# A change to a kernel

A Trainium2 kernel in Tile for eight cores. Each change is traced through the code before it is run; then its result is given, and at the end why.

## The inputs

From the reference program:

~~~python
D_MODEL = 1024
BATCH = 1
SEQ = 256
DEPTH = 1
CHUNK = 64
EPS = 1e-6
GDN_HEADS = 8
GDN_DK = 128
GDN_DV = 128
GDN_QK = GDN_HEADS * GDN_DK
GDN_V = GDN_HEADS * GDN_DV
CONV_W = 4
RWKV_HEAD = 64
RWKV_WIDTH = D_MODEL
RWKV_HEADS = RWKV_WIDTH // RWKV_HEAD
DECAY_LORA = 64
AAA_LORA = 64
GATE_LORA = 128
RWKV_GN_EPS = 64e-5
GDN_QKV_COLS = 2 * GDN_QK + GDN_V
RWKV_COLS = 3 * RWKV_WIDTH + DECAY_LORA + AAA_LORA + GATE_LORA
IN_WIDTHS = (GDN_QKV_COLS, GDN_V, GDN_HEADS, GDN_HEADS, RWKV_COLS, D_MODEL, D_MODEL)
N_IN_COLS = GDN_QKV_COLS + GDN_V + 2 * GDN_HEADS + RWKV_COLS + 2 * D_MODEL
N_EXPERTS = 32
TOP_K = 4
D_FF = D_MODEL
SWIGLU_ALPHA = 1.702
SWIGLU_LIMIT = 7.0
MOE_BLOCK = 128
kernel_name = "hybrid_gdn_rwkv7_moe_block"
~~~

The reference program's inputs, by name, type and shape, before any split over the cores:

~~~text
x: bfloat16 [1, 256, 1024]
norm_mix: bfloat16 [1, 1024]
w_in: bfloat16 [1, 1024, 9488]
gdn_conv: bfloat16 [1, 4, 3072]
gdn_A_log: bfloat16 [1, 8]
gdn_dt_bias: bfloat16 [1, 8]
gdn_norm: bfloat16 [1, 128]
rwkv_mu: bfloat16 [1, 3328]
rwkv_w0: bfloat16 [1, 1024]
rwkv_w2: bfloat16 [1, 64, 1024]
rwkv_a0: bfloat16 [1, 1024]
rwkv_a2: bfloat16 [1, 64, 1024]
rwkv_g2: bfloat16 [1, 128, 1024]
rwkv_k_k: bfloat16 [1, 1024]
rwkv_k_a: bfloat16 [1, 1024]
rwkv_r_k: bfloat16 [1, 16, 64]
rwkv_ln_w: bfloat16 [1, 1024]
rwkv_ln_b: bfloat16 [1, 1024]
proj_a: bfloat16 [1, 1024, 1024]
proj_b: bfloat16 [1, 1024, 1024]
w_out: bfloat16 [1, 1024, 1024]
norm_ffn: bfloat16 [1, 1024]
router_w: bfloat16 [1, 1024, 32]
router_b: bfloat16 [1, 32]
w_gate_up: bfloat16 [1, 32, 1024, 2048]
b_gate_up: bfloat16 [1, 32, 2048]
w_down: bfloat16 [1, 32, 1024, 1024]
b_down: bfloat16 [1, 32, 1024]
norm_final: bfloat16 [1024]
~~~

## The kernel

This version passes the check below. Parts that the changes do not touch are left out, as marked.

~~~python
import numpy as np
import ml_dtypes
from concourse import mybir
import concourse.bass as bass
AF = mybir.ActivationFunctionType
ALU = mybir.AluOpType
AX = mybir.AxisListType
bf = mybir.dt.bfloat16
f32 = mybir.dt.float32
f16 = mybir.dt.float16
E8 = ("core_a", "core_b", "hbm")
P = 128
LAM = float(np.exp(-0.5))
CAP = 64
GROUP = [list(range(8))]
def input_shard_spec():
    last = (None, E8)
    return {
        "gdn_A_log": last, "gdn_dt_bias": last,
        "rwkv_w0": last, "rwkv_a0": last, "rwkv_k_k": last, "rwkv_k_a": last,
        "rwkv_ln_w": last, "rwkv_ln_b": last,
        "rwkv_r_k": (None, E8, None),
# ... lines 23 to 28 left out
def _consts():
# ... lines 30 to 44 left out
    iota = np.tile(np.arange(P)[None, :], (P, 1)) * 1.0
# ... lines 46 to 50 left out
    return persist_b, persist_f, mix_b, mix_f, own.astype(np.float32)
def dbg(name, ap):
    pass
def kernel(tc, ins, outs):
    nc = tc.nc
    V, A, G, PE, SP = nc.vector, nc.scalar, nc.gpsimd, nc.tensor, nc.sync
# ... lines 57 to 63 left out
    spid = SP.partition_id()
# ... lines 65 to 67 left out
        tc.sbuf_pool(name="wres", bufs=1) as wres,
        tc.sbuf_pool(name="persist", bufs=1) as per,
        tc.psum_pool(name="ps", bufs=8) as psp,
    ):
        def bank(dtype=f32):
            n = 512 if dtype == f32 else 1024
            return psp.tile([P, n], dtype, tag="ps", name="ps")
        chunks = {}
        queue = []
        def throttled(dst, src):
            i = SP.dma_start(out=dst, in_=src)
            if len(queue) >= 4:
                tc.add_manual_dep(i.ins, queue[-4].ins.name,
                                  mybir.DependencyInfo(mybir.DependencyClass.Sync, mybir.DependencyReason.DATA),
                                  reason="few weight loads in flight")
            queue.append(i)
        def load_g(e, half, pool, tag):
            t = pool.tile([P, 8, 1024], bf, tag=tag, name=f"g{e}{half}")
            for k in range(0, 8):
                throttled(t[:, k], wg[0, e][k * P:(k + 1) * P, half * 1024:(half + 1) * 1024])
            chunks[e, half] = t
        def load_d(e, pool, tag):
            t = pool.tile([P, 8, 1024], bf, tag=tag, name=f"d{e}")
            for k in range(8):
                throttled(t[:, k], wd[0, e][k * P:(k + 1) * P])
            chunks[e, 2] = t
        cpb = per.tile([P, 4 * P], bf, name="cpb")
        cpf = per.tile([P, 3 * P], f32, name="cpf")
        identb, triB, onesB, blk64 = (cpb[:, i * P:(i + 1) * P] for i in range(4))
        identf, blk4, iota = cpf[:, 0:P], cpf[:, P:2 * P], cpf[:, 2 * P:3 * P]
        prm = per.tile([P, 64], f32, name="prm")
        bgu = per.tile([P, 2, 32], f32, name="bgu")
        own = per.tile([P, 1], f32, name="own")
        nfin = per.tile([P, 256], bf, name="nfin")
        rbB = per.tile([P, 32], bf, name="rbB")
        bd = per.tile([4, 1024], bf, name="bd")
        ident16 = per.tile([P, P], f16, name="ident16")
        eps6 = per.tile([P, 1], f32, name="eps6")
        epsg = per.tile([P, 1], f32, name="epsg")
        qsc = per.tile([P, 1], f32, name="qsc")
        V.memset(eps6[:], 1e-6)
        V.memset(epsg[:], 64e-5)
        V.memset(qsc[:], float(-0.5 * np.log(128.0)))
        xsel = per.tile([P, 8, 4 * CAP], bf, name="xsel")
        SgT = per.tile([P, 2, 2, P], bf, name="SgT")
        GT = per.tile([4, 2, P], bf, name="GT")
        mix_cm = tc.sbuf_pool(name="mix", bufs=1)
        mix = mix_cm.__enter__()
        def T1(shape, dtype=f32, name="t", tag=None, bufs=1):
            return mix.tile(shape, dtype, name=name, tag=tag or name, bufs=bufs)
        winp_cm = tc.sbuf_pool(name="winp", bufs=1)
        winp = winp_cm.__enter__()
        win = winp.tile([P, 8, 1424], bf, name="win")
        win_v = ins["w_in"][0].rearrange("(k p) c -> p k c", p=P)
        offs = [4112, 5136, 6160, 0, 1024, 2048, 3072, 7440, 8464]
        mu = ins["rwkv_mu"][0]
        cw = ins["gdn_conv"][0]
        L = SP.dma_start
        xx = per.tile([P, 4, 1024], bf, name="xx", tag="slotA")
        x_sb = xx[:, 0:2]
        xn = xx[:, 2:4].bitcast(f16)
        nmB = T1([P, 1024], bf, "nmB", "rk4")
        rows = T1([64, P], bf, "rows")
        cmb = T1([P, 12 * P], bf, "cmb")
        rwmask = cmb[:, 0:4 * P]
# ... lines 133 to 138 left out
        alog = T1([P, 2], bf, "alog")
        def row(r, nm):
            L(out=rows[r:r + 1], in_=ins[nm][:, :])
        def wslice(n):
            L(out=win[:, :, 256 + n * P:256 + (n + 1) * P], in_=win_v[:, :, bass.ds(spid * P + offs[n], P)])
        for tt in range(2):
            L(out=x_sb[:, tt], in_=ins["x"][0][tt * P:(tt + 1) * P])
        L(out=nmB[:], in_=ins["norm_mix"][0:1, :].to_broadcast([P, 1024]))
        L(out=cpb[:], in_=d_pb[:])
        L(out=win[:, :, 0:256], in_=win_v[:, :, 7184:7440])
        L(out=rows[0:3], in_=mu[0:3072].rearrange("(r c) -> r c", c=1024)[:, bass.ds(spid * P, P)])
        L(out=rows[3:5], in_=mu[3072:3328].rearrange("(r c) -> r c", c=P))
        row(5, "rwkv_w0")
        row(6, "rwkv_a0")
        wslice(1)
        row(7, "rwkv_k_k")
        row(8, "rwkv_k_a")
        L(out=rows[9:10], in_=ins["rwkv_r_k"][0].rearrange("h n -> (h n)").unsqueeze(0))
        wslice(0)
        L(out=wa2[0:64, 0], in_=ins["rwkv_w2"][0])
        L(out=wa2[64:128, 1], in_=ins["rwkv_a2"][0])
        wslice(2)
        for j in range(4):
            L(out=rows[32 + 3 * j:35 + 3 * j],
              in_=cw[j].rearrange("(b c) -> b c", c=1024)[:, bass.ds(spid * P, P)])
            if j == 1:
                wslice(4)
        wslice(3)
        L(out=g2[:], in_=ins["rwkv_g2"][0])
        L(out=rows[45:53], in_=ins["norm_ffn"][0].rearrange("(r c) -> r c", c=P))
        row(44, "gdn_norm")
        wslice(5)
        L(out=rows[53:54], in_=ins["norm_ffn"][:, bass.ds(spid * P, P)])
        row(54, "rwkv_ln_w")
        row(55, "rwkv_ln_b")
        L(out=win[:, :, 1408:1424], in_=win_v[:, :, 4096:4112])
        wslice(6)
        L(out=alog[:, 0:1], in_=ins["gdn_A_log"][0:1, 0:1].to_broadcast([P, 1]))
        L(out=alog[:, 1:2], in_=ins["gdn_dt_bias"][0:1, 0:1].to_broadcast([P, 1]))
        L(out=tri_f[:], in_=d_mf[:])
        wslice(7)
        L(out=cmb[:], in_=d_mb[:])
        wslice(8)
        wpa = T1([P, 2, 8, P], bf, "wpa")
        wo = T1([P, 8, P], bf, "wo")
        xown = T1([P, 2, P], bf, "xown")
        rwb = T1([P, 32], bf, "rwb")
        bgr = T1([32, 256], bf, "bgr")
        nf_src = ins["norm_final"].rearrange("(d c) -> d c", c=256)
        def late_loads():
            L(out=wpa[:, 0], in_=ins["proj_a"][0].rearrange("(k p) c -> p k c", p=P))
            L(out=wpa[:, 1], in_=ins["proj_b"][0].rearrange("(k p) c -> p k c", p=P))
            L(out=wo[:], in_=ins["w_out"][0].rearrange("(k p) c -> p k c", p=P))
            L(out=xown[:], in_=ins["x"][0].rearrange("(t p) c -> p t c", p=P)[:, :, bass.ds(spid * P, P)])
            L(out=cpf[:], in_=d_pf[:])
            L(out=rwb[:], in_=ins["router_w"][0])
# ... lines 195 to 200 left out
        for n in range(7):
# ... lines 202 to 205 left out
            else:
                load_d(n // 3, wres, f"c{n}")
        def col(i):
            return prm[:, i:i + 1]
        G.tensor_copy(out=ident16[:], in_=identb)
        ssx = T1([P, 4], f32, "ssx")
        sqj = xx[:, 2:4]
        for tt in range(2):
            A.activation(out=sqj[:, tt], in_=x_sb[:, tt], func=AF.Square, accum_out=ssx[:, tt:tt + 1])
            A.activation(out=ssx[:, 2 + tt:3 + tt], in_=ssx[:, tt:tt + 1], func=AF.Ln, scale=1.0 / 1024, bias=eps6[:])
            A.activation(out=ssx[:, 2 + tt:3 + tt], in_=ssx[:, 2 + tt:3 + tt], func=AF.Exp, scale=-0.5)
            V.scalar_tensor_tensor(out=xn[:, tt], in0=x_sb[:, tt], scalar=ssx[:, 2 + tt:3 + tt], in1=nmB[:],
                                   op0=ALU.mult, op1=ALU.mult)
        hT = T1([P, 8, 256], f16, "hT", "hT")
        for tt in range(2):
            pst = bank(f16)
            for k in range(8):
                PE.transpose(pst[:, k * P:(k + 1) * P], xn[:, tt, k * P:(k + 1) * P], ident16[:])
            V.tensor_copy(out=hT[:, 0:4, tt * P:(tt + 1) * P], in_=pst[:, 0:512].rearrange("p (k c) -> p k c", c=P))
            A.copy(out=hT[:, 4:8, tt * P:(tt + 1) * P], in_=pst[:, 512:1024].rearrange("p (k c) -> p k c", c=P))
        tp = bank(bf)
        PE.transpose(tp[:, 0:10], rows[0:10], identb[0:10, 0:10])
        V.tensor_copy(out=prm[:, 0:10], in_=tp[:, 0:10])
        V.tensor_scalar(out=prm[:, 10:15], in0=prm[:, 0:5], scalar1=-1.0, scalar2=1.0, op0=ALU.mult, op1=ALU.add)
        V.tensor_scalar(out=prm[:, 15:17], in0=prm[:, 5:7], scalar1=-1.0, scalar2=None, op0=ALU.mult)
        V.tensor_scalar(out=prm[:, 17:18], in0=prm[:, 8:9], scalar1=-1.0, scalar2=1.0, op0=ALU.mult, op1=ALU.add)
        def inproj(c0):
            ps = bank()
            for k in range(8):
                PE.matmul(ps[:, 0:256], win[:, k, c0:c0 + P], hT[:, k, :], start=(k == 0), stop=(k == 7))
            return ps[:, 0:256]
        def sigm(dst, src, bias=None, scale=-1.0, out=None):
            kw = {} if bias is None else {"bias": bias}
            A.activation(out=dst, in_=src, func=AF.Exp, scale=scale, **kw)
            A.activation(out=dst, in_=dst, func=AF.Ln, bias=1.0)
            A.activation(out=dst if out is None else out, in_=dst, func=AF.Exp, scale=-1.0)
        def mix_shift(ps, i, dst):
            shA = T1([P, 257], f32, "shA", "shA", 3)
            G.memset(shA[:, 0:1], 0.0)
            A.activation(out=shA[:, 1:257], in_=ps, func=AF.Copy, scale=col(i))
            V.scalar_tensor_tensor(out=dst, in0=ps, scalar=col(10 + i), in1=shA[:, 0:256], op0=ALU.mult, op1=ALU.add)
        rk4 = T1([P, 5, 256], f32, "rk4")
        rT, kraw, vT, sgw, aa = (rk4[:, i] for i in range(5))
        wa = T1([P, 256], f32, "wa", "q", 4)
        mix_shift(inproj(0), 3, wa[:])
        lo = T1([P, 256], f16, "lo")
        tw = T1([64, 256], f32, "tw", "q", 4)
        sigm(tw[:], wa[0:64], scale=-2.0)
        V.tensor_scalar(out=lo[0:64], in0=tw[:], scalar1=2.0, scalar2=-1.0, op0=ALU.mult, op1=ALU.add)
        V.tensor_copy(out=lo[64:128], in_=wa[64:128])
        xg = T1([P, 256], f32, "xg", "q", 4)
        mix_shift(inproj(128), 4, xg[:])
        sxg = T1([P, 256], f16, "sxg")
        mix_shift(inproj(256 + P), 1, kraw)
        mix_shift(inproj(256), 0, rT)
        psw = bank()
        PE.matmul(psw[:, 0:256], wa2[:, 0], lo[:], start=True, stop=True)
        PE.matmul(psw[:, 256:512], wa2[:, 1], lo[:], start=True, stop=True)
        mix_shift(inproj(256 + 2 * P), 2, vT)
        A.activation(out=sgw, in_=psw[:, 0:256], func=AF.Exp, scale=-1.0, bias=col(15))
        A.activation(out=aa, in_=psw[:, 256:512], func=AF.Exp, scale=-1.0, bias=col(16))
        wsa = rk4[:, 3:5].rearrange("p a t -> p (a t)")
        A.activation(out=wsa, in_=wsa, func=AF.Ln, bias=1.0)
        A.activation(out=wsa, in_=wsa, func=AF.Exp, scale=-1.0)
        onesf = T1([P, P], f32, "onesf")
        G.memset(onesf[:], 1.0)
        PE.transpose(tp[:, 64:88], rows[32:56], identb[32:56, 32:56])
        V.tensor_copy(out=prm[:, 32:56], in_=tp[:, 64:88])
        diag = T1([P, 12, P], bf, "diag")
        for n in (1, 0, 2):
            for j in range(4):
                G.tensor_scalar(out=diag[:, 3 * j + n], in0=identb, scalar1=col(32 + 3 * j + n), scalar2=None, op0=ALU.mult)
        pad = T1([P, 3, 259], f16, "pad")
        G.memset(pad[:, :, 0:3], 0.0)
        for n in (1, 0):
            V.tensor_copy(out=pad[:, n, 3:259], in_=inproj(640 + n * P))
        cs = T1([P, 2, 129], f32, "cs")
        G.memset(cs[:, :, 0:1], 0.0)
# ... lines 284 to 286 left out
        kkr = T1([P, 256], f32, "kkr")
        V.tensor_scalar(out=kkr[:], in0=kraw, scalar1=col(7), scalar2=None, op0=ALU.mult)
        sq = T1([P, 256], bf, "sq", "sq", 2)
        A.activation(out=sq[:], in_=kkr[:], func=AF.Square)
        pk = bank()
        PE.matmul(pk[:, 0:256], blk64, sq[:], start=True, stop=True)
        for c in range(2):
            V.tensor_tensor_scan(out=cs[:, c, 1:129], data0=onesf[:], data1=sgw[:, c * P:(c + 1) * P], initial=0.0,
                                 op0=ALU.mult, op1=ALU.add)
            V.tensor_scalar(out=bpn[:, c:c + 1], in0=cs[:, c, 64:65], scalar1=LAM, scalar2=None, op0=ALU.mult)
            V.tensor_scalar(out=bpn[:, 2 + c:3 + c], in0=cs[:, c, 64:65], scalar1=-LAM, scalar2=None, op0=ALU.mult)
            A.activation(out=Ep[:, c], in_=cs[:, c], func=AF.Exp, scale=-LAM, bias=bpn[:, c:c + 1])
            A.activation(out=En[:, c], in_=cs[:, c, 1:129], func=AF.Exp, scale=LAM, bias=bpn[:, 2 + c:3 + c])
        rs = T1([P, 256], f32, "rs", "q", 4)
        A.activation(out=rs[:], in_=pk[:, 0:256], func=AF.Ln, bias=eps6[:])
        A.activation(out=rs[:], in_=rs[:], func=AF.Exp, scale=-0.5)
        V.tensor_tensor(out=kkr[:], in0=kkr[:], in1=rs[:], op=ALU.mult)
        kp = T1([P, 256], f32, "kp")
        V.tensor_scalar(out=kp[:], in0=aa, scalar1=col(8), scalar2=col(17), op0=ALU.mult, op1=ALU.add)
        V.tensor_tensor(out=kp[:], in0=kp[:], in1=kraw, op=ALU.mult)
        V.tensor_tensor(out=aa, in0=aa, in1=kkr[:], op=ALU.mult)
        ar = T1([P, 2, 2, P], f32, "ar")
        bT = T1([P, 2, P], f32, "bT")
        kT_ = T1([P, 2, P], f32, "kT_")
        def c2(t):
            return (t if isinstance(t, bass.AP) else t[:]).rearrange("p (c t) -> p c t", c=2)
        V.tensor_tensor(out=ar[:, :, 0], in0=c2(kkr), in1=Ep[:, :, 0:128], op=ALU.mult)
        V.tensor_tensor(out=bT[:], in0=c2(aa), in1=En[:], op=ALU.mult)
        V.tensor_tensor(out=ar[:, :, 1], in0=c2(rT), in1=Ep[:, :, 1:129], op=ALU.mult)
        V.tensor_tensor(out=kT_[:], in0=c2(kp), in1=En[:], op=ALU.mult)
        psc = bank()
        for n in (1, 0):
            for j in range(4):
                PE.matmul(psc[:, n * 256:(n + 1) * 256], diag[:, 3 * j + n], pad[:, n, j:j + 256], start=(j == 0), stop=(j == 3))
        V.tensor_copy(out=pad[:, 2, 3:259], in_=inproj(640 + 2 * P))
        mid = per.tile([P, 4, 512], f32, name="mid", tag="slotA")
        sqk, rsn, svz, gtmp = (mid[:, i] for i in range(4))
        sigm(sqk, psc[:])
        V.tensor_tensor(out=sqk, in0=sqk, in1=psc[:], op=ALU.mult)
        sqn = T1([P, 512], bf, "sqn")
        A.activation(out=sqn[:], in_=sqk, func=AF.Square)
# ... lines 328 to 333 left out
        V.tensor_copy(out=ab[:].rearrange("p t c -> p (t c)"), in_=psab[:, 0:32])
        beta = T1([P, 2], f32, "beta")
        araw = T1([P, 2], f32, "araw")
        V.tensor_copy(out=beta[:], in_=ab[:, :, bass.ds(vpid, 1)].rearrange("p t o -> p (t o)"))
        V.tensor_copy(out=araw[:], in_=ab[:, :, bass.ds(vpid + 8, 1)].rearrange("p t o -> p (t o)"))
        sigm(beta[:], beta[:])
        alf = T1([P, 2], f32, "alf")
        V.tensor_copy(out=alf[:], in_=alog[:])
        nA = T1([P, 1], f32, "nA")
        A.activation(out=nA[:], in_=alf[:, 0:1], func=AF.Exp)
        V.tensor_scalar(out=araw[:], in0=araw[:], scalar1=alf[:, 1:2], scalar2=None, op0=ALU.add)
        sp_ = T1([P, 2], f32, "sp_")
        A.activation(out=sp_[:], in_=araw[:], func=AF.Abs)
        A.activation(out=sp_[:], in_=sp_[:], func=AF.Exp, scale=-1.0)
        A.activation(out=sp_[:], in_=sp_[:], func=AF.Ln, bias=1.0)
        V.scalar_tensor_tensor(out=sp_[:], in0=araw[:], scalar=0.0, in1=sp_[:], op0=ALU.max, op1=ALU.add)
        gl_ = T1([P, 2], f32, "gl_")
        V.tensor_scalar(out=gl_[:], in0=sp_[:], scalar1=nA[:], scalar2=-1.0, op0=ALU.mult, op1=ALU.mult)
# ... lines 352 to 357 left out
        A.activation(out=rsn, in_=psn[:], func=AF.Ln, bias=eps6[:])
        A.activation(out=rsn[:, 0:256], in_=rsn[:, 0:256], func=AF.Exp, scale=-0.5, bias=qsc[:])
        A.activation(out=rsn[:, 256:512], in_=rsn[:, 256:512], func=AF.Exp, scale=-0.5)
        qk = T1([P, 2, 2, P], f16, "qk")
        V.tensor_tensor(out=qk[:].rearrange("p n c t -> p (n c t)"), in0=sqk, in1=rsn, op=ALU.mult)
# ... lines 363 to 373 left out
        V.tensor_copy(out=gc[:], in_=psg[:, 256:258])
        DT = T1([P, 2, P], f32, "DT")
        DL = T1([P, 2, P], f32, "DL")
# ... lines 377 to 381 left out
        A.activation(out=DL[:], in_=DL[:], func=AF.Exp, scale=-1.0)
        A.activation(out=DT[:], in_=DT[:], func=AF.Exp)
        egr = T1([P, P], f32, "egr")
        A.activation(out=egr[:], in_=psg[:, P:2 * P], func=AF.Exp)
        kdc = T1([P, 1], f32, "kdc")
        kds = T1([P, 1], f32, "kds")
        V.tensor_copy(out=kdc[:], in_=psg[:, 127:128])
        A.activation(out=kds[:], in_=gc[:, 0:1], func=AF.Exp, scale=-1.0, bias=kdc[:])
        kbs = T1([P, 1], f32, "kbs")
        A.activation(out=kbs[:], in_=gc[:, 1:2], func=AF.Exp)
        V.tensor_tensor(out=kbs[:], in0=kbs[:], in1=beta[:, 1:2], op=ALU.mult)
        V.tensor_tensor(out=DL[:], in0=DL[:], in1=loS.unsqueeze(1).to_broadcast([P, 2, P]), op=ALU.mult)
        G.tensor_tensor(out=DT[:], in0=DT[:], in1=rwmask[:, P:2 * P].unsqueeze(1).to_broadcast([P, 2, P]), op=ALU.mult)
        gvz = T1([P, 2, 256], f16, "gvz")
        gvT = gvz[:, 0].rearrange("p (c t) -> p c t", c=2)
        sz = gvz[:, 1]
        tdk = T1([P, P], f32, "tdk", "q", 4)
        V.tensor_scalar(out=bpn[:, 4:5], in0=cs[:, 0, 128:129], scalar1=-LAM, scalar2=None, op0=ALU.mult)
        A.activation(out=tdk[:], in_=cs[:, 0, 1:129], func=AF.Exp, scale=LAM, bias=bpn[:, 4:5])
        tda = T1([P, 129], f32, "tda", "q", 4)
        A.activation(out=tda[:], in_=cs[:, 1], func=AF.Exp, scale=-LAM)
        dec = T1([P, 4, P], f16, "dec")
        G.tensor_tensor(out=dec[:, 0], in0=kp[:, 0:P], in1=tdk[:], op=ALU.mult)
        G.tensor_tensor(out=dec[:, 1], in0=aa[:, 0:P], in1=tdk[:], op=ALU.mult)
        G.tensor_tensor(out=dec[:, 2], in0=kkr[:, P:2 * P], in1=tda[:, 0:128], op=ALU.mult)
        G.tensor_tensor(out=dec[:, 3], in0=rT[:, P:2 * P], in1=tda[:, 1:129], op=ALU.mult)
        vTb = T1([P, 256], f16, "vTb")
        G.tensor_copy(out=vTb[:], in_=vT)
        qdT = T1([P, P], f16, "qdT")
        G.tensor_tensor(out=qdT[:], in0=qT[:, 1], in1=egr[:], op=ALU.mult)
        sigm(svz, psv[:])
        V.tensor_tensor(out=gvz[:].rearrange("p a t -> p (a t)"), in0=svz, in1=psv[:], op=ALU.mult)
        rk = T1([P, 256], f32, "rk", "q", 4)
        G.tensor_tensor(out=rk[:], in0=rT, in1=kp[:], op=ALU.mult)
        rkb = T1([P, 256], f16, "rkb")
        G.tensor_scalar(out=rkb[:], in0=rk[:], scalar1=col(9), scalar2=None, op0=ALU.mult)
        bon = T1([P, 256], f16, "bon")
        gg = T1([P, 256], f16, "gg")
        gab = T1([P, 2, 256], f16, "gab")
        sga, sgb = gab[:, 0], gab[:, 1]
        psa = bank()
        for n in range(2):
            for k in range(8):
                PE.matmul(psa[:, n * 256:(n + 1) * 256], win[:, k, 1152 + n * P:1280 + n * P], hT[:, k, :], start=(k == 0), stop=(k == 7))
        def side_work(step):
            if step == 0:
                sigm(xg[:], xg[:], out=sxg[:])
            elif step == 1:
                A.activation(out=gtmp, in_=psa[:], func=AF.Exp, scale=-1.0)
            elif step == 2:
                pb = bank()
                PE.matmul(pb[:, 0:256], g2[:], sxg[:], start=True, stop=True)
                PE.matmul(pb[:, 256:512], blk64, rkb[:], start=True, stop=True)
                A.copy(out=gg[:], in_=pb[:, 0:256])
                V.tensor_tensor(out=bon[:], in0=pb[:, 256:512], in1=vTb[:], op=ALU.mult)
            elif step == 3:
                A.activation(out=gtmp, in_=gtmp, func=AF.Ln, bias=1.0)
            elif step == 4:
                A.activation(out=gab[:].rearrange("p a t -> p (a t)"), in_=gtmp, func=AF.Exp, scale=-1.0)
        winp_cm.__exit__(None, None, None)
        mix2_cm = tc.sbuf_pool(name="mix2", bufs=1, reuse_waits="tile")
        mix2 = mix2_cm.__enter__()
        def T(shape, dtype=f32, name="t", tag=None, bufs=1):
            return mix2.tile(shape, dtype, name=name, tag=tag or name, bufs=bufs)
# ... lines 446 to 454 left out
        RM = T1([P, 4, 4, P], f16, "RM", "rk4")
# ... lines 456 to 466 left out
        ps = bank(f16)
        for s in range(4):
            PE.transpose(ps[:, s * P:(s + 1) * P], RM[:, s, 2], ident16[:])
        A.copy(out=MTr[:].rearrange("p s t -> p (s t)"), in_=ps[:, 0:512])
        for s in range(2):
            PE.transpose(ps[:, (4 + s) * P:(5 + s) * P], Mg[:, s], ident16[:])
        A.copy(out=MTg[:].rearrange("p s t -> p (s t)"), in_=ps[:, 512:768])
# ... lines 474 to 476 left out
        ps = bank(f16)
# ... lines 478 to 481 left out
        V.tensor_scalar(out=ktok0[:], in0=ps[:, 0:P], scalar1=kds[:], scalar2=None, op0=ALU.mult)
        V.tensor_scalar(out=ktok1[:], in0=ps[:, P:2 * P], scalar1=kbs[:], scalar2=None, op0=ALU.mult)
# ... lines 484 to 487 left out
        ps = bank(f16)
        for n, src in enumerate((vTb[:, 0:P], vTb[:, P:2 * P], dec[:, 0], dec[:, 2], dec[:, 1])):
            PE.transpose(ps[:, n * P:(n + 1) * P], src, ident16[:])
        A.copy(out=rtok[:, 0:4].rearrange("p a t -> p (a t)"), in_=ps[:, 0:512])
        A.activation(out=rtok[:, 4], in_=ps[:, 512:640], func=AF.Copy, scale=-1.0)
        AV = T([P, 4, 64], f16, "AV")
        ps = bank()
# ... lines 495 to 497 left out
        A.copy(out=AV[:].rearrange("p s v -> p (s v)"), in_=ps[:, 0:256])
        class Chain:
            def __init__(self, nm, M, MT):
                self.nm, self.M, self.MT, self.n = nm, M, MT, len(M)
                self.XY = T([P, 2, self.n, P], f16, f"XY{nm}")
                for a in range(2):
                    G.tensor_copy(out=self.XY[:, a], in_=identb.unsqueeze(1).to_broadcast([P, self.n, P]))
            def cols(self, a, s, b):
                t = self.XY[:, a] if s is None else self.XY[:, a, s]
                w = 1 - a
                if s is None:
                    return t.rearrange("p s (j w b) -> p (s j) w b", w=2, b=b)[:, :, w]
                return t.rearrange("p (j w b) -> p j w b", w=2, b=b)[:, :, w]
            def first(self, li):
                n, b = self.n, 1 << li
                ps = bank()
                for s in range(n):
                    for a, m in ((0, self.M), (1, self.MT)):
                        PE.matmul(ps[:, (2 * s + a) * 64:(2 * s + a + 1) * 64], m[s], self.cols(a, s, b), start=True, stop=True)
                self.R = T([P, n, 2, 64], f16, f"R{self.nm}", f"R{self.nm}", 2)
                V.tensor_tensor(out=self.R[:].rearrange("p s a t -> p s (a t)"), in0=ps[:, 0:n * P].rearrange("p (s t) -> p s t", t=P),
                                in1=lev[:, li * P:(li + 1) * P].unsqueeze(1).to_broadcast([P, n, P]), op=ALU.mult)
            def second(self, li):
                n, b = self.n, 1 << li
                ps = bank()
                for s in range(n):
                    PE.matmul(ps[:, s * 64:(s + 1) * 64], ident16[:], self.cols(0, s, b), start=True, stop=False)
                    PE.matmul(ps[:, s * 64:(s + 1) * 64], self.XY[:, 1, s], self.R[:, s, 0], start=False, stop=True)
                if li < 6:
                    for s in range(n):
                        PE.matmul(ps[:, (n + s) * 64:(n + s + 1) * 64], self.XY[:, 0, s], self.R[:, s, 1], start=True, stop=True)
                A.copy(out=self.cols(0, None, b), in_=ps[:, 0:n * 64].rearrange("p (j b) -> p j b", b=b))
                if li < 6:
                    c = self.cols(1, None, b)
                    V.tensor_tensor(out=c, in0=ps[:, n * 64:2 * n * 64].rearrange("p (j b) -> p j b", b=b), in1=c, op=ALU.add)
        cr = Chain("r", [MTr[:, s] for s in range(4)], [RM[:, s, 2] for s in range(4)])
        cg = Chain("g", [Mg[:, s] for s in range(2)], [MTg[:, s] for s in range(2)])
        for li in range(7):
            cr.first(li)
            if li:
                cg.second(li - 1)
            cr.second(li)
            cg.first(li)
            side_work(li)
        cg.second(6)
        YR = [cr.XY[:, 0, s] for s in range(4)]
        YG = [cg.XY[:, 0, s] for s in range(2)]
        yab = T([P, 2, 256], f16, "yab")
        ro = bank()
        pr_ = bank()
        for h in range(2):
            PE.matmul(pr_[:, h * 64:(h + 1) * 64], YR[h], AV[:, h], start=True, stop=True)
        po = bank()
        ps = bank()
# ... lines 552 to 554 left out
        V.tensor_copy(out=vn0[:], in_=ps[:, 0:P])
        wT = T([P, P], f16, "wT")
        A.activation(out=wT[:], in_=ps[:, P:2 * P], func=AF.Copy, scale=-1.0)
        U0 = T([P, P], f16, "U0")
        V.tensor_copy(out=U0[:], in_=pr_[:, 0:P])
# ... lines 560 to 563 left out
        pr_ = bank()
# ... lines 565 to 567 left out
        ps = bank()
        PE.matmul(ps[:, 0:P], ktok0[:], vn0[:], start=True, stop=True)
        Sbd = T([P, P], f16, "Sbd")
        V.tensor_tensor(out=Sbd[:], in0=pr_[:, 0:P], in1=blk64, op=ALU.mult)
        pr_ = bank()
# ... lines 573 to 575 left out
        WT = T([P, P], f16, "WT")
        A.copy(out=WT[0:64], in_=pr_[0:64, 0:P])
        A.copy(out=WT[64:128], in_=pr_[64:128, P:2 * P])
        S1 = T([P, P], f16, "S1")
        V.tensor_copy(out=S1[:], in_=ps[:, 0:P])
        ps = bank()
        PE.matmul(ps[:, 0:P], YG[1], bvt[:, 1], start=True, stop=False)
        PE.matmul(ps[:, 0:P], wT[:], S1[:], start=False, stop=True)
        pr_ = bank()
# ... lines 585 to 589 left out
        V.tensor_copy(out=vn1[:], in_=ps[:, 0:P])
        PE.matmul(po[:, P:2 * P], qdT[:], S1[:], start=True, stop=False)
        PE.matmul(po[:, P:2 * P], atT[:, 1], vn1[:], start=False, stop=True)
        U1 = T([P, P], f16, "U1")
        V.tensor_copy(out=U1[:], in_=pr_[:, 0:P])
        for h in range(2):
            hv = slice(h * 64, (h + 1) * 64)
            ov = slice(P + h * 64, P + (h + 1) * 64)
            PE.matmul(ro[:, ov], dec[:, 3], Sbd[:, hv], start=True, stop=False)
            PE.matmul(ro[:, ov], RM[:, 2 + h, 1], rtok[:, 1, hv], start=False, stop=False)
            PE.matmul(ro[:, ov], RM[:, 2 + h, 3], U1[:, hv], start=False, stop=True)
        junk = T([P, P], bf, "junk")
        ssg = T([P, 2], f32, "ssg")
        for c in range(2):
            A.activation(out=junk[:, 0:P], in_=po[:, c * P:(c + 1) * P], func=AF.Square, accum_out=ssg[:, c:c + 1])
        A.activation(out=ssg[:], in_=ssg[:], func=AF.Ln, scale=1.0 / 128, bias=eps6[:])
        A.activation(out=ssg[:], in_=ssg[:], func=AF.Exp, scale=-0.5)
        on = T([P, 2, P], f16, "on")
        for c in range(2):
            V.tensor_scalar(out=on[:, c], in0=po[:, c * P:(c + 1) * P], scalar1=ssg[:, c:c + 1], scalar2=None, op0=ALU.mult)
        ps = bank(f16)
        for c in range(2):
            PE.transpose(ps[:, c * P:(c + 1) * P], on[:, c], ident16[:])
        V.scalar_tensor_tensor(out=yab[:, 0], in0=ps[:, 0:256], scalar=col(44), in1=sz[:], op0=ALU.mult, op1=ALU.mult)
        st = T([P, 4, 6], f32, "st")
        mv = T([P, 4, 2], f32, "mv")
        for s in range(4):
            V.bn_stats(out=st[:, s], in_=ro[:, s * 64:(s + 1) * 64])
            V.bn_aggr(out=mv[:, s], in_=st[:, s])
        rsr = T([P, 4], f32, "rsr")
        A.activation(out=rsr[:], in_=mv[:, :, 1:2].rearrange("p s o -> p (s o)"), func=AF.Ln, bias=epsg[:])
        A.activation(out=rsr[:], in_=rsr[:], func=AF.Exp, scale=-0.5)
        orn = T([P, 4, 64], f16, "orn")
        for s in range(4):
            V.tensor_scalar(out=orn[:, s], in0=ro[:, s * 64:(s + 1) * 64], scalar1=mv[:, s, 0:1], scalar2=rsr[:, s:s + 1],
                            op0=ALU.subtract, op1=ALU.mult)
        pr_ = bank(f16)
        for c in range(2):
            PE.transpose(pr_[:, c * P:(c + 1) * P], orn[:, 2 * c:2 * c + 2].rearrange("p s v -> p (s v)"), ident16[:])
        yb = T([P, 256], f32, "yb")
        V.tensor_scalar(out=yb[:], in0=pr_[:, 0:256], scalar1=col(54), scalar2=col(55), op0=ALU.mult, op1=ALU.add)
        V.tensor_tensor(out=yb[:], in0=yb[:], in1=bon[:], op=ALU.add)
        V.tensor_tensor(out=yab[:, 1], in0=yb[:], in1=gg[:], op=ALU.mult)
        dbg("yab", yab[:].rearrange("p a t -> p (a t)"))
        def bcast(dst, src, pat, sem_sets):
            pass
        yall = per.tile([P, 8, 2, 256], f16, name="yall", tag="slotA")
        with tc.collective(replica_groups=GROUP, shared_outs=[yall[:]], sems=1) as cc:
            (recv,) = cc.sems
            inc = cc.remote_dma_broadcast_einops(yall[:].rearrange("p r a t -> p r (a t)"), yab[:].rearrange("p a t -> p (a t)"),
                                                 remote_sem=recv, repeat="R p f -> S p R f")
            cc.wait_inc(recv, inc, acquire=[yall[:]])
        mgt = T([P, 2, 256], f32, "mgt", "XYr")
        for a, gsb in ((0, sga), (1, sgb)):
            ps = bank()
            for k in range(8):
                PE.matmul(ps[:, 0:256], wpa[:, a, k], yall[:, k, a], start=(k == 0), stop=(k == 7))
            V.tensor_tensor(out=mgt[:, a], in0=ps[:, 0:256], in1=gsb[:], op=ALU.mult)
        mT = T([P, 256], f16, "mT")
        V.tensor_tensor(out=mT[:], in0=mgt[:, 0], in1=mgt[:, 1], op=ALU.add)
        dbg("mT", mT[:])
        mall = T1([P, 8, 256], f16, "mall", "hT")
        with tc.collective(replica_groups=GROUP, shared_outs=[mall[:]], sems=1) as cc:
            (recv,) = cc.sems
# ... lines 654 to 656 left out
        ps = bank()
        for tt in range(2):
            for k in range(8):
                PE.matmul(ps[:, tt * P:(tt + 1) * P], mall[:, k, tt * P:(tt + 1) * P], wo[:, k], start=(k == 0), stop=(k == 7))
        V.tensor_tensor(out=x2[:].rearrange("p t c -> p (t c)"), in0=ps[:, 0:256], in1=xown[:].rearrange("p t c -> p (t c)"), op=ALU.add)
        x2b = T([P, 2, P], bf, "x2b")
        V.tensor_copy(out=x2b[:], in_=x2[:])
        lg = T([P, 2, 33], f32, "lg")
        for tt in range(2):
            A.activation(out=junk[:, 0:P], in_=x2[:, tt], func=AF.Square, accum_out=lg[:, tt, 32:33])
        rwf = T([P, 32], f32, "rwf")
        V.tensor_scalar(out=rwf[:], in0=rwb[:], scalar1=col(53), scalar2=None, op0=ALU.mult)
        ps = bank()
        for tt in range(2):
            PE.transpose(ps[:, tt * P:(tt + 1) * P], x2[:, tt], identf)
        x2T = T([P, 256], f32, "x2T", "Rr", 2)
        A.copy(out=x2T[:], in_=ps[:, 0:256])
        ps = bank()
        for tt in range(2):
            PE.matmul(ps[:, tt * 32:(tt + 1) * 32], x2T[:, tt * P:(tt + 1) * P], rwf[:], start=True, stop=True)
        V.tensor_copy(out=lg[:, :, 0:32], in_=ps[:, 0:64].rearrange("p (t c) -> p t c", t=2))
        xh = per.tile([P, 2, 2048], bf, name="xh", tag="slotA")
# ... lines 679 to 689 left out
        V.tensor_reduce(out=ls[:], in_=lgall[:].rearrange("p r c -> p c r"), axis=AX.X, op=ALU.add)
        lsv = ls[:].rearrange("p (t c) -> p t c", t=2)
        r2 = T([P, 2], f32, "r2")
        A.activation(out=r2[:], in_=lsv[:, :, 32:33].rearrange("p t o -> p (t o)"), func=AF.Ln, scale=1.0 / 1024, bias=eps6[:])
        A.activation(out=r2[:], in_=r2[:], func=AF.Exp, scale=-0.5)
# ... lines 695 to 712 left out
        V.reciprocal(out=sm[:], in_=sm[:])
# ... lines 714 to 718 left out
        V.tensor_copy(out=gml[:].rearrange("p t a e -> p (t a) e"), in_=gm[:].rearrange("p t a e -> p (t a) e")[:, :, bass.ds(vpid * 4, 4)])
        mb = T([P, 2, 4], bf, "mb")
        V.tensor_copy(out=mb[:], in_=gml[:, :, 1])
        ps = bank()
        PE.matmul(ps[:, 0:4], triB, mb[:, 0], start=True, stop=True)
        PE.matmul(ps[:, 4:8], triB, mb[:, 1], start=True, stop=False)
        PE.matmul(ps[:, 4:8], onesB, mb[:, 0], start=False, stop=True)
        pos = T([P, 2, 4], f32, "pos")
        V.tensor_tensor(out=pos[:].rearrange("p t e -> p (t e)"), in0=ps[:, 0:8], in1=mb[:].rearrange("p t e -> p (t e)"), op=ALU.mult)
        V.tensor_scalar(out=pos[:], in0=pos[:], scalar1=-1.0, scalar2=None, op0=ALU.add)
        S = T([P, 2, 4, CAP], bf, "S", "XYg")
        Sg = T([P, 2, 4, CAP], bf, "Sg", "MTr")
        for tt in range(2):
            for e in range(4):
                V.tensor_scalar(out=S[:, tt, e], in0=iota[:, 0:CAP], scalar1=pos[:, tt, e:e + 1], scalar2=None, op0=ALU.is_equal)
                G.tensor_scalar(out=Sg[:, tt, e], in0=S[:, tt, e], scalar1=gml[:, tt, 0, e:e + 1], scalar2=None, op0=ALU.mult)
        for k in range(8):
            ps = bank()
            for tt in range(2):
                PE.matmul(ps[:, 0:4 * CAP], hs[:, tt, k * P:(k + 1) * P], S[:, tt].rearrange("p e s -> p (e s)"),
                          start=(tt == 0), stop=(tt == 1))
            if k % 2 == 0:
                V.tensor_scalar(out=xsel[:, k], in0=ps[:, 0:4 * CAP], scalar1=col(45 + k), scalar2=None, op0=ALU.mult)
            else:
                A.activation(out=xsel[:, k], in_=ps[:, 0:4 * CAP], func=AF.Copy, scale=col(45 + k))
        ps = bank(bf)
        for pr in range(2):
            for tt in range(2):
                PE.transpose(ps[:, (pr * 2 + tt) * P:(pr * 2 + tt + 1) * P],
                             Sg[:, tt, 2 * pr:2 * pr + 2].rearrange("p e s -> p (e s)"), identb)
        V.tensor_copy(out=SgT[:].rearrange("p a b c -> p (a b c)"), in_=ps[:, 0:512])
        gb4 = T([P, 2, 4], bf, "gb4")
        V.tensor_copy(out=gb4[:], in_=gml[:, :, 0])
        ps = bank(bf)
        for tt in range(2):
            PE.transpose(ps[0:4, tt * P:(tt + 1) * P], gb4[:, tt], identb)
        V.tensor_copy(out=GT[:].rearrange("p a c -> p (a c)"), in_=ps[0:4, 0:256])
        tpb = bank(bf)
        PE.transpose(tpb[:, 0:32], bgr[:, 0:256:2], identb[0:32, 0:32])
        PE.transpose(tpb[:, 32:64], bgr[:, 1:256:2], identb[0:32, 0:32])
        V.tensor_copy(out=bgu[:].rearrange("p h m -> p (h m)"), in_=tpb[:, 0:64])
        mix2_cm.__exit__(None, None, None)
        mix_cm.__exit__(None, None, None)
        with (
            tc.sbuf_pool(name="late", bufs=1, reuse_waits="tile") as late,
            tc.sbuf_pool(name="moe", bufs=1) as mp,
        ):
            load_g(2, 1, late, "c7")
            load_d(2, late, "c8")
            load_g(3, 0, late, "c9")
            load_g(3, 1, late, "c10")
            load_d(3, wres, "c0")
            act = {}
            yE = mp.tile([P, 2, 1024], bf, name="yE")
            for e in range(4):
                psG, psL = bank(), bank()
                for m in range(8):
                    for off, ps in ((0, psG), (1, psL)):
                        for k in range(8):
                            PE.matmul(ps[:, m * CAP:(m + 1) * CAP], chunks[e, m // 4][:, k, (m % 4) * 256 + off:(m % 4 + 1) * 256:2],
                                      xsel[:, k, e * CAP:(e + 1) * CAP], start=(k == 0), stop=(k == 7))
                t1 = mp.tile([P, 8, CAP], f32, name="t1")
                t2 = mp.tile([P, 8, CAP], f32, name="t2")
                sg = mp.tile([P, 8, CAP], f32, name="sg")
                a = mp.tile([P, 8, CAP], bf, name="act", tag=f"act{e % 2}")
                v3 = lambda p: p[:].rearrange("p (m s) -> p m s", s=CAP)
                V.tensor_tensor(out=t1[:], in0=v3(psG), in1=bgu[:, 0, e * 8:(e + 1) * 8].unsqueeze(2).to_broadcast([P, 8, CAP]), op=ALU.add)
                V.tensor_tensor(out=t2[:], in0=v3(psL), in1=bgu[:, 1, e * 8:(e + 1) * 8].unsqueeze(2).to_broadcast([P, 8, CAP]), op=ALU.add)
                V.tensor_scalar(out=t1[:], in0=t1[:], scalar1=7.0, scalar2=None, op0=ALU.min)
                A.activation(out=sg[:], in_=t1[:], func=AF.Exp, scale=-1.702)
                V.tensor_scalar(out=t2[:], in0=t2[:], scalar1=7.0, scalar2=-7.0, op0=ALU.min, op1=ALU.max)
                A.activation(out=sg[:], in_=sg[:], func=AF.Ln, bias=1.0)
# ... lines 791 to 815 left out
            z = mp.tile([P, 8, 256], bf, name="z", tag="yE")
# ... lines 817 to 821 left out
            for r in range(8):
                PE.matmul(ps[:, 0:256], identb, z[:, r], start=(r == 0), stop=(r == 7))
            fj = mp.tile([P, 256], f32, name="fj", tag="t1")
            fs = mp.tile([P, 2], f32, name="fs")
            A.activation(out=fj[:], in_=ps[:, 0:256], func=AF.Square, accum_out=fs[:, 0:1])
            ps2 = bank()
            PE.matmul(ps2[:, 0:1], blk4, fs[:, 0:1], start=True, stop=True)
            A.activation(out=fs[:, 1:2], in_=ps2[:, 0:1], func=AF.Ln, scale=1.0 / 1024, bias=eps6[:])
            A.activation(out=fs[:, 1:2], in_=fs[:, 1:2], func=AF.Exp, scale=-0.5)
            fo = mp.tile([P, 256], bf, name="fo", tag="act0")
            V.scalar_tensor_tensor(out=fo[:], in0=ps[:, 0:256], scalar=fs[:, 1:2], in1=nfin[:], op0=ALU.mult, op1=ALU.mult)
            fall = mp.tile([P, 8, 256], bf, name="fall", tag="yE")
            with tc.collective(replica_groups=GROUP, shared_outs=[fall[:]], sems=1) as cc:
                (recv,) = cc.sems
                inc = cc.remote_dma_broadcast_einops(fall[:], fo[:], remote_sem=recv, repeat="R p f -> S p R f")
                cc.wait_inc(recv, inc, acquire=[fall[:]])
            ov = outs[0][0].rearrange("(t r a) (d c) -> t d a r c", t=2, r=8, c=256)
            for b in range(8):
                eng = (SP, A)[b % 2]
                eng.dma_start(out=ov[b // 4, b % 4], in_=fall[b * 16:(b + 1) * 16])
~~~

## The check

Each version is built for the chip and then run in the instruction-level simulator with its race detector on. The run must end, and the outputs must be finite and agree with the reference within bounds. A version can fail by a data race, a semaphore race, a deadlock, NaN or inf, wrong values, a read of memory that it has not written, or a refusal by the build. The simulator fills memory that was never written with NaN and refuses most reads of bytes that still belong to an earlier tile. Tile gives a tile its slot at its first write; tiles of one tag take their slots in the order in which the code first writes them, while other ready work may be reordered; a deadlock over slots is found when the kernel is built.

## Change 1, to the kernel above

~~~diff
--- before.py
+++ after.py
@@ -113,8 +113,13 @@
         GT = per.tile([4, 2, P], bf, name="GT")
         mix_cm = tc.sbuf_pool(name="mix", bufs=1)
         mix = mix_cm.__enter__()
+        mixe_cm = tc.sbuf_pool(name="mixe", bufs=1, side="right")
+        mixe = mixe_cm.__enter__()
+        late1_cm = tc.sbuf_pool(name="late1", bufs=1, side="right", reuse_waits="tile")
+        LONG = {"rows", "wpa", "wo", "xown", "rwb", "bgr", "hT", "gab"}
         def T1(shape, dtype=f32, name="t", tag=None, bufs=1):
-            return mix.tile(shape, dtype, name=name, tag=tag or name, bufs=bufs)
+            pool = mix if (tag or name) in LONG else mixe
+            return pool.tile(shape, dtype, name=name, tag=tag or name, bufs=bufs)
         winp_cm = tc.sbuf_pool(name="winp", bufs=1)
         winp = winp_cm.__enter__()
         win = winp.tile([P, 8, 1424], bf, name="win")
@@ -150,19 +155,19 @@
         L(out=rows[3:5], in_=mu[3072:3328].rearrange("(r c) -> r c", c=P))
         row(5, "rwkv_w0")
         row(6, "rwkv_a0")
+        row(7, "rwkv_k_k")
         wslice(1)
-        row(7, "rwkv_k_k")
         row(8, "rwkv_k_a")
         L(out=rows[9:10], in_=ins["rwkv_r_k"][0].rearrange("h n -> (h n)").unsqueeze(0))
-        wslice(0)
+        for j in range(4):
+            L(out=rows[10 + 3 * j:13 + 3 * j],
+              in_=cw[j].rearrange("(b c) -> b c", c=1024)[:, bass.ds(spid * P, P)])
+            if j == 1:
+                wslice(0)
+        wslice(2)
         L(out=wa2[0:64, 0], in_=ins["rwkv_w2"][0])
         L(out=wa2[64:128, 1], in_=ins["rwkv_a2"][0])
-        wslice(2)
-        for j in range(4):
-            L(out=rows[32 + 3 * j:35 + 3 * j],
-              in_=cw[j].rearrange("(b c) -> b c", c=1024)[:, bass.ds(spid * P, P)])
-            if j == 1:
-                wslice(4)
+        wslice(4)
         wslice(3)
         L(out=g2[:], in_=ins["rwkv_g2"][0])
         L(out=rows[45:53], in_=ins["norm_ffn"][0].rearrange("(r c) -> r c", c=P))
@@ -224,11 +229,11 @@
             V.tensor_copy(out=hT[:, 0:4, tt * P:(tt + 1) * P], in_=pst[:, 0:512].rearrange("p (k c) -> p k c", c=P))
             A.copy(out=hT[:, 4:8, tt * P:(tt + 1) * P], in_=pst[:, 512:1024].rearrange("p (k c) -> p k c", c=P))
         tp = bank(bf)
-        PE.transpose(tp[:, 0:10], rows[0:10], identb[0:10, 0:10])
-        V.tensor_copy(out=prm[:, 0:10], in_=tp[:, 0:10])
-        V.tensor_scalar(out=prm[:, 10:15], in0=prm[:, 0:5], scalar1=-1.0, scalar2=1.0, op0=ALU.mult, op1=ALU.add)
-        V.tensor_scalar(out=prm[:, 15:17], in0=prm[:, 5:7], scalar1=-1.0, scalar2=None, op0=ALU.mult)
-        V.tensor_scalar(out=prm[:, 17:18], in0=prm[:, 8:9], scalar1=-1.0, scalar2=1.0, op0=ALU.mult, op1=ALU.add)
+        PE.transpose(tp[:, 0:22], rows[0:22], identb[0:22, 0:22])
+        V.tensor_copy(out=prm[:, 0:22], in_=tp[:, 0:22])
+        V.tensor_scalar(out=prm[:, 22:27], in0=prm[:, 0:5], scalar1=-1.0, scalar2=1.0, op0=ALU.mult, op1=ALU.add)
+        V.tensor_scalar(out=prm[:, 27:29], in0=prm[:, 5:7], scalar1=-1.0, scalar2=None, op0=ALU.mult)
+        V.tensor_scalar(out=prm[:, 29:30], in0=prm[:, 8:9], scalar1=-1.0, scalar2=1.0, op0=ALU.mult, op1=ALU.add)
         def inproj(c0):
             ps = bank()
             for k in range(8):
@@ -239,11 +244,15 @@
             A.activation(out=dst, in_=src, func=AF.Exp, scale=scale, **kw)
             A.activation(out=dst, in_=dst, func=AF.Ln, bias=1.0)
             A.activation(out=dst if out is None else out, in_=dst, func=AF.Exp, scale=-1.0)
+        diag = T1([P, 12, P], bf, "diag")
+        for n in (1, 0, 2):
+            for j in range(4):
+                G.tensor_scalar(out=diag[:, 3 * j + n], in0=identb, scalar1=col(10 + 3 * j + n), scalar2=None, op0=ALU.mult)
         def mix_shift(ps, i, dst):
             shA = T1([P, 257], f32, "shA", "shA", 3)
             G.memset(shA[:, 0:1], 0.0)
             A.activation(out=shA[:, 1:257], in_=ps, func=AF.Copy, scale=col(i))
-            V.scalar_tensor_tensor(out=dst, in0=ps, scalar=col(10 + i), in1=shA[:, 0:256], op0=ALU.mult, op1=ALU.add)
+            V.scalar_tensor_tensor(out=dst, in0=ps, scalar=col(22 + i), in1=shA[:, 0:256], op0=ALU.mult, op1=ALU.add)
         rk4 = T1([P, 5, 256], f32, "rk4")
         rT, kraw, vT, sgw, aa = (rk4[:, i] for i in range(5))
         wa = T1([P, 256], f32, "wa", "q", 4)
@@ -262,19 +271,13 @@
         PE.matmul(psw[:, 0:256], wa2[:, 0], lo[:], start=True, stop=True)
         PE.matmul(psw[:, 256:512], wa2[:, 1], lo[:], start=True, stop=True)
         mix_shift(inproj(256 + 2 * P), 2, vT)
-        A.activation(out=sgw, in_=psw[:, 0:256], func=AF.Exp, scale=-1.0, bias=col(15))
-        A.activation(out=aa, in_=psw[:, 256:512], func=AF.Exp, scale=-1.0, bias=col(16))
+        A.activation(out=sgw, in_=psw[:, 0:256], func=AF.Exp, scale=-1.0, bias=col(27))
+        A.activation(out=aa, in_=psw[:, 256:512], func=AF.Exp, scale=-1.0, bias=col(28))
         wsa = rk4[:, 3:5].rearrange("p a t -> p (a t)")
         A.activation(out=wsa, in_=wsa, func=AF.Ln, bias=1.0)
         A.activation(out=wsa, in_=wsa, func=AF.Exp, scale=-1.0)
         onesf = T1([P, P], f32, "onesf")
         G.memset(onesf[:], 1.0)
-        PE.transpose(tp[:, 64:88], rows[32:56], identb[32:56, 32:56])
-        V.tensor_copy(out=prm[:, 32:56], in_=tp[:, 64:88])
-        diag = T1([P, 12, P], bf, "diag")
-        for n in (1, 0, 2):
-            for j in range(4):
-                G.tensor_scalar(out=diag[:, 3 * j + n], in0=identb, scalar1=col(32 + 3 * j + n), scalar2=None, op0=ALU.mult)
         pad = T1([P, 3, 259], f16, "pad")
         G.memset(pad[:, :, 0:3], 0.0)
         for n in (1, 0):
@@ -302,7 +305,7 @@
         A.activation(out=rs[:], in_=rs[:], func=AF.Exp, scale=-0.5)
         V.tensor_tensor(out=kkr[:], in0=kkr[:], in1=rs[:], op=ALU.mult)
         kp = T1([P, 256], f32, "kp")
-        V.tensor_scalar(out=kp[:], in0=aa, scalar1=col(8), scalar2=col(17), op0=ALU.mult, op1=ALU.add)
+        V.tensor_scalar(out=kp[:], in0=aa, scalar1=col(8), scalar2=col(29), op0=ALU.mult, op1=ALU.add)
         V.tensor_tensor(out=kp[:], in0=kp[:], in1=kraw, op=ALU.mult)
         V.tensor_tensor(out=aa, in0=aa, in1=kkr[:], op=ALU.mult)
         ar = T1([P, 2, 2, P], f32, "ar")
@@ -423,6 +426,9 @@
         for n in range(2):
             for k in range(8):
                 PE.matmul(psa[:, n * 256:(n + 1) * 256], win[:, k, 1152 + n * P:1280 + n * P], hT[:, k, :], start=(k == 0), stop=(k == 7))
+        tp2 = bank(bf)
+        PE.transpose(tp2[:, 0:24], rows[32:56], identb[32:56, 32:56])
+        V.tensor_copy(out=prm[:, 32:56], in_=tp2[:, 0:24])
         def side_work(step):
             if step == 0:
                 sigm(xg[:], xg[:], out=sxg[:])
@@ -517,19 +523,24 @@
                 self.R = T([P, n, 2, 64], f16, f"R{self.nm}", f"R{self.nm}", 2)
                 V.tensor_tensor(out=self.R[:].rearrange("p s a t -> p s (a t)"), in0=ps[:, 0:n * P].rearrange("p (s t) -> p s t", t=P),
                                 in1=lev[:, li * P:(li + 1) * P].unsqueeze(1).to_broadcast([P, n, P]), op=ALU.mult)
+            def both(self, b):
+                t = self.XY[:]
+                n = self.n
+                ap = [list(t.ap[0]), [n * P - b, 2], [2 * b, n * 64 // b], [1, b]]
+                return bass.AP(tensor=t.tensor, offset=t.offset + b, ap=ap)
             def second(self, li):
                 n, b = self.n, 1 << li
+                na = 2 if li < 6 else 1
                 ps = bank()
-                for s in range(n):
-                    PE.matmul(ps[:, s * 64:(s + 1) * 64], ident16[:], self.cols(0, s, b), start=True, stop=False)
-                    PE.matmul(ps[:, s * 64:(s + 1) * 64], self.XY[:, 1, s], self.R[:, s, 0], start=False, stop=True)
-                if li < 6:
+                for a in range(na):
                     for s in range(n):
-                        PE.matmul(ps[:, (n + s) * 64:(n + s + 1) * 64], self.XY[:, 0, s], self.R[:, s, 1], start=True, stop=True)
-                A.copy(out=self.cols(0, None, b), in_=ps[:, 0:n * 64].rearrange("p (j b) -> p j b", b=b))
-                if li < 6:
-                    c = self.cols(1, None, b)
-                    V.tensor_tensor(out=c, in0=ps[:, n * 64:2 * n * 64].rearrange("p (j b) -> p j b", b=b), in1=c, op=ALU.add)
+                        PE.matmul(ps[:, (a * n + s) * 64:(a * n + s + 1) * 64], self.XY[:, 1 - a, s], self.R[:, s, a], start=True, stop=True)
+                if na == 2:
+                    c = self.both(b)
+                    V.tensor_tensor(out=c, in0=ps[:, 0:2 * n * 64].rearrange("p (a j b) -> p a j b", a=2, b=b), in1=c, op=ALU.add)
+                else:
+                    c = self.cols(0, None, b)
+                    V.tensor_tensor(out=c, in0=ps[:, 0:n * 64].rearrange("p (j b) -> p j b", b=b), in1=c, op=ALU.add)
         cr = Chain("r", [MTr[:, s] for s in range(4)], [RM[:, s, 2] for s in range(4)])
         cg = Chain("g", [Mg[:, s] for s in range(2)], [MTg[:, s] for s in range(2)])
         for li in range(7):
@@ -631,6 +642,10 @@
         V.tensor_tensor(out=yb[:], in0=yb[:], in1=bon[:], op=ALU.add)
         V.tensor_tensor(out=yab[:, 1], in0=yb[:], in1=gg[:], op=ALU.mult)
         dbg("yab", yab[:].rearrange("p a t -> p (a t)"))
+        mixe_cm.__exit__(None, None, None)
+        late1 = late1_cm.__enter__()
+        load_g(2, 1, late1, "c7")
+        load_d(2, late1, "c8")
         def bcast(dst, src, pat, sem_sets):
             pass
         yall = per.tile([P, 8, 2, 256], f16, name="yall", tag="slotA")
@@ -763,11 +778,9 @@
             tc.sbuf_pool(name="late", bufs=1, reuse_waits="tile") as late,
             tc.sbuf_pool(name="moe", bufs=1) as mp,
         ):
-            load_g(2, 1, late, "c7")
-            load_d(2, late, "c8")
             load_g(3, 0, late, "c9")
-            load_g(3, 1, late, "c10")
-            load_d(3, wres, "c0")
+            load_g(3, 1, wres, "c0")
+            load_d(3, wres, "c1")
             act = {}
             yE = mp.tile([P, 2, 1024], bf, name="yE")
             for e in range(4):
@@ -839,3 +852,4 @@
             for b in range(8):
                 eng = (SP, A)[b % 2]
                 eng.dma_start(out=ov[b // 4, b % 4], in_=fall[b * 16:(b + 1) * 16])
+        late1_cm.__exit__(None, None, None)
~~~

### Trace

1. Hunks in order.
   - `T1` splits into `mix` (left, the `LONG` names) and `mixe` (right). `late1` is declared on the right.
   - Loads of `rows`: the conv taps go from partitions `32 + 3 * j` to `10 + 3 * j`, and the `wslice` calls change places among the other loads.
   - The first transpose covers `rows[0:22]` into `tp[:, 0:22]`. Derived scalars move to `prm` columns 22 to 29.
   - `diag` is built earlier, from `col(10 + 3 * j + n)`.
   - `mix_shift`, `sgw`, `aa` and `kp` use the new columns. The old `rows[32:56]` transpose is removed.
   - After `psa`, a new bank `tp2` takes the transpose of `rows[32:56]` into `prm[:, 32:56]`.
   - `Chain.second` drops the identity matmul and adds XY through the hand-built pattern `both`.
   - `mixe` closes after `yab`. `late1` opens and takes c7 and c8; `late` keeps c9; `load_g(3, 1)` goes to c0 and `load_d(3)` to c1.
   - `late1` is closed at the end.

2. Pool split. Are the same bytes needed? Every tag has exactly one home: `mall` has tag `hT`, which is in `LONG`, and `nmB`, `rk4` and `RM` share `rk4` in `mixe`. The sum of `mix`, `mixe` and the larger of `winp` and `mix2` is unchanged. The two sides are separate stacks, so closing `mixe` under an open `mix2` breaks no nesting.

3. Is a `mixe` tile used after its close? The later printed reads are `wpa`, `sga`/`sgb` (`gab`), `mall`, `wo`, `xown`, `rwb` and `bgr`, all in `LONG`. `bon`, `gg` and `sz` are read before the close. The allocations of `x2` and `lgall` are in lines left out, so nothing is claimed on them.

4. Space for `late1`. c7 and c8 take 2 × 8 × 1024 × 2 = 32768 bytes. The printed `mixe` tags include `rk4` 5120, `cmb` 3072, `q` about 4128, `shA` 3084, `diag` 3072, `pad` 1554, `ar` 2048, and about twenty of 512 to 1032. They sum to about 41 KB, so `late1` fits in what `mixe` gives back. In the expert phase the pools `late` and `late1` hold three 16 KiB chunks where `late` held four.

5. Loads against release. Can SP block for ever? c7 and c8 wait on the readers of `mixe` tiles, all of which come before `yab` is complete and need no later SP load. c0 held (0,0) and c1 holds (0,1). Their new contents wait on expert 0's gate matmuls, which need only c0, c1 and `xsel`. Experts 1 and 2 use c3 to c8, and expert 3 uses c9, c0 and c1. `queue[-4]` always points backwards. No cycle forms.

6. First `rows` transpose. Which partitions are written? Partitions 0 to 2 and 3 to 4 come from mu, then 5, 6, 7, 8 and 9. Conv: j=0 gives 10:13, j=1 gives 13:16, j=3 gives 19:22. All of 0:22 is filled, and the identity slice is 22 by 22. The sources of `prm[:, 22:27]`, `27:29` and `29:30` are columns 0:5, 5:7 and 8. The readers agree: `col(22 + i)`, 27, 28 and 29. `diag` for n=2, j=3 reads column 21, which is written. No overlap with 32:56.

7. Chain pattern. For `cr`, n=4, b=1: offset 1, dims [511, 2], [2, 256], [1, 1]. a=0 visits 1, 3, ..., 511; a=1 starts at 1 + 511 = 512 and visits 512, 514, ..., 1022. That is w=1 for a=0 and w=0 for a=1, as in `cols`. Middle, b=8: offset 8, a-step 504, [16, 32], [1, 8]; a=1 starts at 512. At b=32: [64, 8], and the last run of a=1 ends at 512 + 448 + 31 = 991, inside 1024. At li=6 `cols(0, None, 64)` is used alone. The partition step is `t.ap[0]` and later dims stay inside the row, as the Trainium skill's SBUF page requires.

8. Chain arithmetic. a=0 multiplies `XY[:, 1, s]` by `R[:, s, 0]`, a=1 `XY[:, 0, s]` by `R[:, s, 1]`, as before. The old identity product equals the added `in1=c`. Columns reach (1·4+3+1)·64 = 512 fp32, one bank. Each group is a single matmul with `start=True` on its own columns, so clearing bits in the bank harms no open sum. The add has one PSUM input and one SBUF input, which is legal on VectorE.

9. Second `rows` transpose: `PE.transpose(tp2[:, 0:24], rows[32:56], identb[32:56, 32:56])`. Who writes each of partitions 32 to 55? `row(44, "gdn_norm")` writes 44; `rows[45:53]` comes from `norm_ffn`; then 53, 54 and 55. The former writer of 32 to 43 was `rows[32 + 3 * j:35 + 3 * j]`, now `rows[10 + 3 * j:13 + 3 * j]`. No printed line writes 32 to 43 any longer.

10. Could another line fill them? `rows` is a fresh tile of tag `rows` with one buffer in `mix`, so no earlier tile of that tag left data there. No printed memset touches it. Lines 133 to 138 sit between the `cmb` views and `alog`; in the earlier version every row read was loaded by DMA, so it needed no fill, but those lines are unseen. On the printed lines, 12 partitions × 128 bf16 are read without ever having been written, on every schedule.

11. Consequence. PE takes NaN bytes from 32 to 43 and `V.tensor_copy(out=prm[:, 32:56], ...)` copies the results on. Columns 32 to 43 have no reader now. But a transpose is `in.T @ identity`, and if NaN × 0 is evaluated, columns 44 to 55 are spoiled too, including `col(44)` for `yab` and `col(53)` for the router. In either case the illegal read itself comes first.

12. `tp2` as a bank: `psa` is held until step 1 of `side_work`, and `tp2` is released after its copy, so eight slots suffice. `col(44)`, 45 to 52, 53, 54 and 55 are all read after this copy.

13. Weighing. The pool move, column renumbering, `both` pattern and chunk reuse close. The stale slice `rows[32:56]` stays open and is certain on the printed lines. The forecast is a read of never-written memory at the `tp2` transpose, with NaN as the alternative label if only the values are caught.

Verdict before the run: it reads memory that it has not written, or goes out of bounds (chance of passing: 8 in 100).

### Result

The version produced NaN or inf.

~~~text
concourse.bass_interp.WorkerFailure: Worker process crashed during simulation: 1 (exit code 1), 2 (exit code 1), 3 (exit code 1), 4 (exit code 1), 5 (exit code 1), 6 (exit code 1), 7 (exit code 1), 8 (exit code 1)
Worker 1 raised bass_rust.NonfiniteError: ps_614 has 1536 nan elements, 50%
(The other workers' errors are in this exception's `raised`, and on stderr.)
~~~

## Trying a fix

Steps 9 to 11 found it: `ps_614` is `tp2`, whose transpose writes 24 × 128 = 3072 elements; the unfilled partitions 32 to 43 give 12 × 128 = 1536 NaN, 50%. A repair can define those partitions; zeroing them keeps the quadrant-aligned slice and columns 44 to 55.

~~~diff
--- before.py
+++ after.py
@@ -134,4 +134,5 @@
         nmB = T1([P, 1024], bf, "nmB", "rk4")
         rows = T1([64, P], bf, "rows")
+        V.memset(rows[32:44], 0.0)
         cmb = T1([P, 12 * P], bf, "cmb")
         rwmask = cmb[:, 0:4 * P]
~~~

The memset fills exactly the 12 missing partitions, starts at partition 32 and overlaps none of the row loads, so all 24 transposed columns become finite. It adds no space. The build and the earlier instructions already passed; the remaining risk is a second fault behind the first, in the `both` pattern, the reuse of `mixe` bytes by `late1`, or chunks c0 and c1. The trace closes these on the printed lines, so a pass is likely. Chance of passing: 88 in 100.

The patched version passed the check.

The run confirms that zeroed partitions 32 to 43 clear the NaN and that nothing behind it fails the check, though the patched version was not run on a chip. The patch cures the fault: each row transposed is now written. It costs one extra VectorE memset, and twelve columns without a printed reader are still transposed. Packing the twelve loaded rows into `rows[32:44]`, transposing only that slice and renumbering their readers should mend it too.

## Why change 1 failed

The first part of the rule is the check's own: memory that was never written holds NaN. The second is seen here: the copy reads `tp2[:, 0:24]` in full, whether or not its results are used. Before the change the conv loads into `rows[32 + 3 * j:35 + 3 * j]` filled those partitions.

In the failing version `prm` columns 32 to 43 have no printed reader, so on the printed lines the bad values would go nowhere. On a chip, not run, the twelve columns would come from leftover bytes; whether a leftover NaN would spread to the loaded columns there is not shown.

The trace in hindsight. The fault was found, but it was expected as a refused read and came as NaN in the transpose's result. Step 9 decided it, with "No printed line writes 32 to 43 any longer".

Step 11 is false in "In either case the illegal read itself comes first": the message is a `NonfiniteError` on the written `ps_614`. Its open doubt about NaN × 0 is settled for the simulator, where the columns of the loaded rows stayed finite.

Step 4 is slightly high in "`q` about 4128": the largest printed `q` tile is 256 × 4 = 1024 bytes, times 4 is 4096. Its fit still holds.

Step 5's chunk order leans partly on left-out lines. Step 12's "eight slots suffice" was a guess, which the patched version's pass supports.

To carry over. When rows of a packed tile are moved to other partitions, list the writer of every partition in each slice still transposed, including rows whose copied results nobody reads, because the simulator flags NaN in the transpose's output when a copy reads it.
